# A change to a kernel

A Trainium2 kernel in raw Bass. Each change is traced through the code before it is run; then its result is given, and at the end why.

## The inputs

From the reference program:

~~~python
D_MODEL = 1024
BATCH = 1
SEQ = 512
DEPTH = 2
GRID_W = 64
CTX_LEN = 256
N_EVEN = (DEPTH + 1) // 2
N_ODD = DEPTH // 2
EPS = 1e-6
ROPE_THETA = 10000.0
CONV_K = 5
Q_BLOCK = 128
DN_HEADS = 8
DN_DK = 128
DN_DV = 128
DN_CHUNK = 64
SSD_HEADS = 16
SSD_HEAD_DIM = 64
SSD_GROUPS = 2
SSD_STATE = 128
SSD_CHUNK = 128
SSD_INNER = SSD_HEADS * SSD_HEAD_DIM
DA_HEADS = 8
DA_DIM = 64
MLA_HEADS = 8
MLA_Q_RANK = 512
MLA_KV_RANK = 256
MLA_NOPE = 128
MLA_ROPE = 64
MLA_V = 128
FFN_HIDDEN = ((8 * D_MODEL + 3 * 256 - 1) // (3 * 256)) * 256
DN_QK = DN_HEADS * DN_DK
DN_VW = DN_HEADS * DN_DV
SSD_BC = SSD_GROUPS * SSD_STATE
EV_CONV = 2 * DN_QK + DN_VW + SSD_INNER + 2 * SSD_BC
EV_GATE = DN_VW + SSD_INNER
EV_SMALL = 4 * DN_HEADS + 2 * SSD_HEADS
EV_IN = EV_CONV + EV_GATE + EV_SMALL
EV_CONV_SPLITS = [DN_QK, 2 * DN_QK, 2 * DN_QK + DN_VW, 2 * DN_QK + DN_VW + SSD_INNER, 2 * DN_QK + DN_VW + SSD_INNER + SSD_BC]
EV_MIX = DN_VW + SSD_INNER
DA_QK = DA_HEADS * 2 * DA_DIM
~~~

The reference program's inputs, by name, type and shape:

~~~text
x: float32 [1, 512, 1024]
c: float32 [1, 1024]
ctx: float32 [1, 256, 1024]
c_ctx: float32 [1024]
ada_w: float32 [2, 1024, 6144]
ada_b: float32 [2, 6144]
norm_mix: float32 [2, 1024]
norm_ffn: float32 [2, 1024]
ffn_w_in: float32 [2, 1024, 5632]
ffn_w_out: float32 [2, 2816, 1024]
ev_w_in: float32 [1, 1024, 6720]
ev_conv_w: float32 [1, 5, 4608]
ev_conv_b: float32 [1, 4608]
dn_a_log: float32 [1, 2, 8]
dn_dt_bias: float32 [1, 2, 8]
dn_norm: float32 [1, 128]
ssd_a_log: float32 [1, 2, 16]
ssd_dt_bias: float32 [1, 2, 16]
ssd_d: float32 [1, 16]
ssd_norm: float32 [1, 1024]
ev_w_out: float32 [1, 2048, 1024]
od_w_in: float32 [1, 1024, 3904]
da_q_norm: float32 [1, 64]
da_k_norm: float32 [1, 64]
da_lambda: float32 [1, 4, 64]
da_sub_norm: float32 [1, 128]
mla_q_a_norm: float32 [1, 512]
mla_w_uq: float32 [1, 512, 1536]
mla_kv_a_norm: float32 [1, 256]
mla_w_ukv: float32 [1, 256, 2048]
mla_q_norm: float32 [1, 192]
mla_k_norm: float32 [1, 192]
od_w_out: float32 [1, 2048, 1024]
~~~

## The kernel

This version passes the check below. Parts that the changes do not touch are left out, as marked.

~~~python
import math
from contextlib import ExitStack
import numpy as np
import concourse.bass as bass
from concourse import mybir
P = 128
D = 1024
KD = D // P
LAT = 512
CTX = 256
T = LAT + CTX
NT = T // P
# ... lines 13 to 41 left out
BS = 32
# ... lines 43 to 71 left out
def constants():
# ... lines 73 to 85 left out
    out[:, C_DIAG:C_DIAG + P] = (i[:, None] // BS) == (i[None, :] // BS)
# ... lines 87 to 96 left out
    table, slab, use, chunk = {}, 0, 0, 0
# ... lines 98 to 102 left out
            stages += [(f"fi{layer}{g}", n, 1), (f"fo{layer}{g}", 4, 1)]
    for name, n, wide in stages:
        table[name] = (slab, n, use, chunk)
        slab += n
        chunk += (2 * n if wide else n) - (name == "lat1")
        use += n if wide else n // 2
    return table
GROUPS = (8, 8, 6)
ATT_ORDER = (8, 9, 10, 0, 11, 1, 12, 2, 13, 3, 14, 4, 15, 5, 6, 7)
ORDER = ((4, 5, 0, 1, 2, 3), (5, 4, 3, 2, 1, 0))
INTRA = (4, 5, 0, 3, 1, 2)
SITEMS = ((0, 4), (0, 5), (1, 4), (1, 5), (0, 0), (0, 3), (0, 1), (0, 2), (1, 0), (1, 3), (1, 1), (1, 2))
SUNITS = {0: (0, 0), 1: (0, 1), 2: (1, 0), 3: (1, 1), 4: (0, 2), 6: (0, 3), 7: (0, 4), 8: (0, 5), 9: (1, 2), 10: (1, 3), 11: (1, 4),
          12: (1, 5)}
SFIN = {2: ((0, 4),), 3: ((0, 5),), 4: ((1, 4),), 5: ((1, 5),), 8: ((0, 1),), 9: ((0, 2),), 10: ((0, 0),), 11: ((0, 3),),
        12: ((1, 1), (1, 2)), 13: ((1, 3), (1, 0))}
HALVES = {1: ((0, LAT), (LAT, T)), 2: ((0, LAT), (LAT, T)), 3: ((0, CTX), (CTX, LAT))}
WHOLE = {1: 6, 2: 4, 3: 6}
SQUARED = {r: [(k, (0, 1)) for k in range(WHOLE[r])] + [(k, (x,)) for x in range(2) for k in range(WHOLE[r], KD)] for r in (1, 2, 3)}
SQUARED0 = {r: sum(len(SQUARED[x]) for x in range(1, r)) for r in (1, 2, 3)}
ADDED = {r: [(k, parts) for k, parts in SQUARED[r] if 0 < k < KD - 1] for r in (1, 2, 3)}
ADDED0 = {r: sum(len(ADDED[x]) for x in range(1, r)) for r in (1, 2, 3)}
# ... lines 125 to 131 stand in the diff
          "sd_gf": ("dn_gg", 10), "sd_e": ("dn_e", 12), "sd_rhs": ("dn_rhs", 24), "sd_rha": ("dn_sq", 4),
          "ss_sq": ("dn_orec", 12), "ss_ln": ("dn_oln", 12), "ss_root": ("dn_og", 12), "sd_high": ("dn_y6", 12),
          "sd_low": ("dn_ot", 12), "sd_cb": ("dn_at", 36), "sd_gm": ("dn_ke", 12), "sd_m": ("rec_acc", 12),
          "sd_yi": ("rec_sd", 16), "ss_t": ("rec_t", 20), "ss_acc": ("rec_o", 24), "ss_s": ("rec_s", 20),
          "ss_out": ("rec_r", 20), "ss_x": ("rec_vs", 20), "ss_sd": ("rec_m", 20), "ss_zm": ("rec_ob", 24),
          "sd_dte": ("rec_vn", 24), "ss_ecp": ("dn_x5", 12), "ss_ec": ("dn_xe5", 12), "x_back0": ("ld_dk", 32), "x_back1": ("ld_dq", 32),
          "at_x": ("un_rot", 21), "at_m": ("un_add", 21), "at_s": ("un_ss", 37), "at_r": ("un_rec", 37),
          "da_in0": ("consts_in", 16), "da_in1": ("small_in", 64), "ml_in0": ("mix_hi", 16), "ml_in1": ("lam_sum", 1),
          "at_w": ("un_root", 37), "at_p": ("un_raw", 37), "an_hi": ("la_hi", 6),
          "an_lo": ("la_lo", 6), "an_n": ("la_n", 6), "an_rec": ("la_rec", 2), "an_root": ("la_root", 2),
          "an_sq": ("la_sq", 6), "an_ss": ("la_ss", 6)}
def small_vectors(a):
    v = np.zeros((P, SMALL), np.float32)
    def put(col, src):
        src = np.asarray(src).reshape(-1, P)
        v[:, col:col + src.shape[0]] = src.T
    put(V_ADAB, a["ada_b"])
    put(V_NMIX, a["norm_mix"])
    put(V_NFFN, a["norm_ffn"])
    put(V_C, a["c"])
    put(V_CCTX, a["c_ctx"])
    put(V_CONVB, a["ev_conv_b"])
# ... lines 154 to 221 left out
def build(nc, a, out, scr):
# ... lines 223 to 228 left out
    def sig(name):
        name = SHARED[name][0] if name in SHARED else name
        if name not in table:
            table[name] = whole.enter_context(nc.semaphore(name))
        return table[name]
    def past(name):
        return SHARED[name][1] if name in SHARED else 0
    def tile(stack, name, shape, dt=f32):
        return stack.enter_context(nc.sbuf_tensor(name, [P] + shape, dt))
    with whole:
# ... lines 239 to 256 left out
        ps = whole.enter_context(nc.psum_tensor("ps", [P, 8, 512], f32))
# ... lines 258 to 319 left out
        with ExitStack() as st:
            TTs = tile(st, "TTs", [NT, 2, 4, P])
# ... lines 322 to 331 left out
            KE = tile(st, "KE", [NT, 4, P])
            KEsys = tile(st, "KEsys", [BS, BS])
            bpad, bsys = tile(st, "bpad", [2, BS]), tile(st, "bsys", [2, BS])
            bsc = tile(st, "bsc", [2, BS])
            ksm, krc, kcol, qcol = (tile(st, n, [BS]) for n in ("ksm", "krc", "kcol", "qcol"))
# ... lines 337 to 341 left out
            with ExitStack() as s3:
                Vall = tile(s3, "Vall", [2, BS, BS])
                Wall, WT0c = tile(s3, "Wall", [BS, BS]), tile(s3, "WT0c", [BS, BS])
            with ExitStack() as s3:
                X5 = [tile(s3, f"X5{j}", [4, BS]) for j in range(NT)]
                X6 = [tile(s3, f"X6{j}", [4, 64]) for j in range(2)]
# ... lines 348 to 350 left out
            KEc = Sall[:, :, :, :].rearrange("p d h n -> p (d h n)").rearrange("p (i s) -> p i s", s=BS)
            Bs = [banks(2 * d, 2, BS * BS).rearrange("p (i n) -> p i n", i=BS) for d in range(2)]
            Wc, WTc = (Wall[:, :, :], KEc), (WT0c[:, :, :], KEsys[:, :, :])
            dsq = TTs[:, 0:3, :, :, :].rearrange("p c d h n -> p (c d h n)").rearrange("p (h t) -> p h t", h=4)
            dout = ktok[:, :, :].rearrange("p c n -> p (c n)").rearrange("p (h t) -> p h t", h=4)
            oacc = dv[:, :, :].rearrange("p h t -> p (h t)").rearrange("p (c h n) -> p c h n", c=NT, h=4)
            R6 = dv[:, :, :].rearrange("p h t -> p (h t)")[:, 0:24 * 64].rearrange("p (s n) -> p s n", n=64)
# ... lines 358 to 380 left out
        das, dak, mkh, mkl, mqh, mql, mrs = ([place(f"{n}{j}", at + (b0, b1)[j], shape, f32r) for j in range(2)] for n, at, b0, b1, shape in (
# ... lines 382 to 408 left out
        def load_slab(sp, n, i):
            w = width(n, i)
            sp.wait_ge(sig("slab_lo"), 2 * i + n + 1)
            for x in range(2):
                h = slice(x * w // 2, (x + 1) * w // 2)
# ... lines 414 to 423 left out
        def hi_slab(act, n, i, before=None):
# ... lines 425 to 428 left out
            nc.scalar.activation(Wh[n % 2][:, 0:w], raw[n % 2][:, 0:w], ACT.Copy).then_inc(sig("slab_hi"), 1)
# ... lines 430 to 437 left out
        def product(pe, pair, use, lhs, rhs, k, w, m=P, order=None, ready=None, cols=None, done="gemm_done", span=None):
            if use is not None:
                pe.wait_ge(sig(f"gemm_evac{pair}"), use + 1)
            for s, c in enumerate(order or range(k)):
# ... lines 442 to 445 left out
                for b, at, t0, t1 in cols or ((0, 0, 0, min(w, 512)), (1, 0, 512, w)):
                    if t1 <= t0:
                        continue
                    o = ps[0:m, 2 * pair + b, at:at + t1 - t0]
# ... lines 450 to 537 left out
        def pe_fo_split(pe):
            n0, ns, u0, c0 = S["fo02"]
            first, n = sum(GROUPS[:2]), GROUPS[2]
            def chunk(k, j, **more):
# ... lines 542 to 548 left out
                at = (k % 2) * P
                product(pe, k % 2, lhs=lambda c: (lw[:, c, at:at + P], ll[:, c, at:at + P]),
# ... lines 551 to 607 left out
        def pe_setup(pe):
            pe.wait_ge(sig("ones_set"), 1)
            pe_norm(pe, 0, T)
            pe.wait_ge(sig("silu_c"), 1)
            def step(c):
# ... lines 613 to 618 left out
                for cc, (h, l) in enumerate(((wide(Wh[0]), wide(Wl[0])), (wide(gWh, KD, P), wide(gWl, KD, P)))):
# ... lines 620 to 625 left out
                    if c == KD - 1:
                        ins.then_inc(sig("gates_done" if cc else "gemm_done"), 1)
# ... lines 628 to 637 left out
            pe.wait_ge(sig("gate_rows"), 1)
# ... lines 639 to 668 left out
        def block32(x):
            return slice(BS * x, BS * x + BS)
        def pe_deltanet(pe, g):
            for q, c in enumerate(INTRA):
                tc = slice(c * P, (c + 1) * P)
# ... lines 674 to 686 left out
                ins.then_inc(sig("dn_kk"), 1)
            pe.wait_ge(sig("ld_dq"), 16 * g + 16)
            pe.wait_ge(sig("ld_dv"), 16 * g + 16)
            for q, c in enumerate(INTRA):
                tc = slice(c * P, (c + 1) * P)
                if q:
                    pe.wait_ge(sig("dn_qc"), 6 * g + q)
                for h in range(4):
                    ins = nc.tensor.matmul(ps[:, 4, h * P:(h + 1) * P], dk[:, h, tc], dq[:, h, tc], start=True, stop=True)
                ins.then_inc(sig("dn_qk"), 1)
                if q:
                    pe.wait_ge(sig("dn_kv"), 12 * g + 2 * q)
                for b, src in ((6, dk), (7, dv)):
                    for h in range(4):
                        ins = nc.tensor.transpose(ps[:, b, h * P:(h + 1) * P], src[:, h, tc], ident)
                ins.then_inc(sig("dn_tr"), 1)
            pe.wait_ge(sig("dn_sq"), 2 * g + 2)
            pe.wait_ge(sig("dn_qc"), 6 * g + 6)
            for c in range(NT):
                for h in range(4):
                    ins = nc.tensor.matmul(ps[:, 4, 2 * (4 * c + h):2 * (4 * c + h) + 2], dsq[:, h, c * P:(c + 1) * P], ones[:, 0:2],
# ... lines 708 to 722 stand in the diff
                if q >= 2:
                    pe.wait_ge(sig("dn_ye5"), 6 * g + q - 1)
                for h in range(4):
                    for a in range(4):
                        nc.tensor.matmul(ps[block32(a ^ 1), b, h * BS:(h + 1) * BS], X5[q][block32(a), h, :],
                                         WTc[1 - a % 2][block32(a), :, 4 * c + h], start=True, stop=True)
                    for d, a in ((0, 1), (1, 2)):
                        ins = nc.tensor.matmul(ps[block32(a), b - 2, h * BS:(h + 1) * BS], WTc[d][block32(a), :, 4 * c + h],
# ... lines 731 to 744 stand in the diff
                if q >= 2:
                    pe.wait_ge(sig("dn_tt"), 6 * g + q - 1)
                for h in range(4):
                    for d in range(2):
                        near, away = slice(64 * d, 64 * d + 64), slice(64 - 64 * d, 128 - 64 * d)
                        ins = nc.tensor.matmul(ps[near, 2 + q % 2, h * 64:(h + 1) * 64], X6[q % 2][away, h, :],
                                               TTs[away, c, d, h, away], start=True, stop=True)
                ins.then_inc(sig("dn_y6"), 1)
            pe.wait_ge(sig("dn_w"), past("dn_w") + 3 * g + 3)
            pe.wait_ge(sig("dn_kv"), 12 * g + 12)
# ... lines 755 to 762 stand in the diff
                    pe.wait_ge(sig("dn_tx1"), past("dn_tx1") + g + 1)
                if s >= 2:
                    corner(s - 2, INTRA[s - 2])
            pe.wait_ge(sig("dn_tt"), 6 * g + 6)
            def turned(f):
                pe.wait_ge(sig("dn_on"), 6 * g + f + 1)
                if f >= 2:
                    pe.wait_ge(sig("dn_og"), 6 * g + f - 1)
                for h in range(4):
                    ins = nc.tensor.transpose(ps[:, 6 + f % 2, h * P:(h + 1) * P], oacc[:, FINAL[f][0], h, :], ident)
                ins.then_inc(sig("dn_ot"), 1)
            for k in range(NT):
                cs = [ORDER[d][k] for d in range(2)]
                if k:
                    for bank, src, name in ((0, dk, "rec_ks"), (2, dq, "rec_qs")):
                        for d in range(2):
                            tc = slice(cs[d] * P, (cs[d] + 1) * P)
                            pe.wait_ge(sig("rec_s"), 10 * g + 2 * (k - 1) + d + 1)
                            if k > 1 and bank == 2:
                                pe.wait_ge(sig("rec_t"), 10 * g + 2 * (k - 2) + d + 1)
                            for h in range(4):
                                ins = nc.tensor.matmul(ps[:, bank + d, h * P:(h + 1) * P], src[:, h, tc], Sst[d][:, h, :],
                                                       start=True, stop=True)
                            ins.then_inc(sig(name), 1)
                for d in range(2):
# ... lines 788 to 791 left out
                    for h in range(4):
                        ins = nc.tensor.matmul(ps[:, 4 + d, h * P:(h + 1) * P], TTs[:, cs[d], d, h, :], r[:, h, :],
# ... lines 794 to 805 left out
                for d in range(2):
                    pe.wait_ge(sig("rec_vn"), 12 * g + 2 * k + d + 1)
                    pe.wait_ge(sig("dn_at"), 18 * g + 3 * INTRA.index(cs[d]) + 3)
# ... lines 809 to 841 left out
        def scol(j, c, d, g, h0=0, n=8):
            at = 16 + 16 * d + 8 * g + h0
            return gcol[:, j, c, at:at + n]
        def pe_ssd(pe):
            def turned(n):
                g, c = SITEMS[n]
                tc = slice(c * P, (c + 1) * P)
# ... lines 849 to 874 left out
            def within(n):
# ... lines 876 to 880 left out
                for h in range(8):
                    half = slice(64 * (h % 2), 64 * (h % 2) + 64)
# ... lines 883 to 885 left out
            def read(slot, d):
# ... lines 887 to 890 left out
                tc = slice(c * P, (c + 1) * P)
# ... lines 892 to 899 left out
            def spread(slot, d):
# ... lines 901 to 904 left out
                tc = slice(c * P, (c + 1) * P)
# ... lines 906 to 910 left out
                for j in range(4):
                    at = 16 * g + 8 * d + 2 * j
                    ins = nc.tensor.matmul(ps[:, 6, j * P:(j + 1) * P], heads_of[0:64, 64 * at:64 * at + P],
# ... lines 914 to 989 left out
        def latent(t, k):
            at = LAT * min(k, 4) + T * max(k - 4, 0)
            return t[:, at:at + (LAT if k < 4 else T)]
# ... lines 993 to 1067 left out
        def pe_attention(pe):
            def scores(i, n):
# ... lines 1070 to 1078 left out
                for b, t0, t1, bank, c in four:
                    tq = slice(x * P, (x + 1) * P) if kind == "da" else slice((2 * x + b) * P, (2 * x + b + 1) * P)
# ... lines 1081 to 1086 left out
                    for y, (q, k) in enumerate(terms):
                        ins = nc.tensor.matmul(ps[:, bank, c:c + t1 - t0], q, k, start=(y == 0 and (b, t0) != (0, 512)),
                                               stop=(y == len(terms) - 1), skip_group_check=True)
# ... lines 1090 to 1181 left out
        def act_sums(act, r, w, wides, ready=None, weights=None):
# ... lines 1183 to 1196 left out
            nc.scalar.activation(rstd[:, 0:w], banks(6, 2, w), ACT.Ln, scale=1.0 / D, bias=epsc[:, 0:1]).then_inc(sig("rstd_ln"), 1)
            act.wait_ge(sig("rstd_ln"), r + 1)
            nc.scalar.activation(rstd[:, 0:w], rstd[:, 0:w], ACT.Exp, scale=-0.5).then_inc(sig("rstd_done"), 1)
        def act_high(act, r, w, layer, part, k):
# ... lines 1201 to 1206 left out
            if k % 2:
                ins.then_inc(sig("mdl_shift"), 1)
                act.wait_ge(sig("mdl_shift"), 4 * r + k // 2 + 1)
                ins = nc.scalar.activation(Hh[:, k, 0:w], x[:, 0:w], ACT.Copy)
# ... lines 1211 to 1221 left out
        def act_root(act, r, x):
            t0, t1 = HALVES[r][x]
            act.wait_ge(sig("nq_ss"), 2 * (r - 1) + x + 1)
            nc.scalar.activation(nrs[:, t0:t1], ps[:, 6 + x, 0:t1 - t0], ACT.Ln, scale=1.0 / D, bias=epsc[:, 0:1]).then_inc(sig("nq_ln"), 1)
            act.wait_ge(sig("nq_ln"), 2 * (r - 1) + x + 1)
            nc.scalar.activation(nrs[:, t0:t1], nrs[:, t0:t1], ACT.Exp, scale=-0.5).then_inc(sig("nq_rs"), 1)
# ... lines 1228 to 1290 left out
        def act_in0(act, gates):
            n0, ns, u0, c0 = S["in0"]
            def copy_out(i, jj, cc):
                act.wait_ge(sig("gemm_done"), 4 * i + c0 + 2 * jj + cc + 1)
                act.wait_ge(sig("conv_step"), 16 * i + 4 * (2 * jj + cc) + 4)
                nc.scalar.activation(ubuf[cc][:, 2:514], ps[:, 2 * cc, :], ACT.Copy)
                nc.scalar.activation(ubuf[cc][:, 516:772], ps[:, 2 * cc + 1, 0:256], ACT.Copy)\
# ... lines 1298 to 1301 left out
                nc.scalar.activation(ybuf[cc][:, 0:770], ubuf[cc][:, 0:770], ACT.Copy, scale=vec[:, ds(V_TAP + m, 1)])\
# ... lines 1303 to 1312 left out
            def conv_body(i, gates=None):
# ... lines 1314 to 1317 left out
                if gates:
                    act.wait_ge(sig("small_in"), 48)
                    nc.scalar.activation(sil[:, :, :], sil[:, :, :], ACT.Silu).then_inc(sig("silu_c"), 1)
# ... lines 1321 to 1332 left out
            def gate_body(i, last, taken=False):
                for jj in range(2):
                    if not (last and jj == 1) and not (taken and jj == 0):
                        hi_slab(act, n0 + 18 + jj + 1, i, before=4 * i + c0 + 36 + 2 * jj)
                    for cc in range(2):
                        if last and jj == 1 and cc == 1:
                            act.wait_ge(sig("cum_ready"), 6)
                            for j in (2, 3, 4):
                                nc.scalar.activation(gcol[:, j, :, :], gcol[:, j, :, :], ACT.Exp).then_inc(sig("cum_exp"), 1)
# ... lines 1342 to 1351 left out
        def act_deltanet(act, g):
            def diagonal(q, c):
                act.wait_ge(sig("dn_ke"), 6 * g + q + 1)
                for a in range(2):
                    ins = nc.scalar.activation(KEc[block32(a), :, 4 * c:4 * c + 4].rearrange("p i s -> p s i"),
                                               KE[block32(a), c, :, block32(a)], ACT.Copy)
                ins.then_inc(sig("dn_kc"), 1)
            nc.scalar.preload_act_table_set("natural_log_exp_and_others")
            for q, c in enumerate(INTRA):
                act.wait_ge(sig("dn_d"), 6 * g + q + 1)
                nc.scalar.activation(ATs[:, c, 0, :, :].rearrange("p h n -> p (h n)"), ps[:, q % 2, :], ACT.Exp).then_inc(sig("dn_e"), 1)
                if q:
                    diagonal(q - 1, INTRA[q - 1])
            diagonal(NT - 1, INTRA[NT - 1])
            def taken(q, c):
                act.wait_ge(sig("dn_qk"), past("dn_qk") + 6 * g + q + 1)
                nc.scalar.activation(ATs[:, c, 1, :, :].rearrange("p h n -> p (h n)"), ps[:, 4, :], ACT.Copy)\
                    .then_inc(sig("dn_qc"), 1)
                act.wait_ge(sig("dn_tr"), 6 * g + q + 1)
                nc.scalar.activation(ktok[:, c, :], ps[:, 6, :], ACT.Copy).then_inc(sig("dn_kv"), 1)
            def scaled_values(c):
                for h in range(4):
                    ins = nc.scalar.activation(vtok[:, c, h * P:(h + 1) * P], ps[:, 7, h * P:(h + 1) * P], ACT.Copy,
                                               scale=kcol[:, 4 * c + h:4 * c + h + 1])
                ins.then_inc(sig("dn_kv"), 1)
            taken(0, INTRA[0])
            act.wait_ge(sig("dn_sv"), past("dn_sv") + SV * g + 5)
            act.wait_ge(sig("dn_z"), past("dn_z") + 4 * g + 2)
            nc.scalar.activation(Vall[:, :, :, :].rearrange("p d i n -> p d (i n)")[:, :, 0:BS * BS:BS + 1], bsc[:, :, :], ACT.Copy)\
                .then_inc(sig("dn_sv"), 1)
            act.wait_ge(sig("dn_ks"), past("dn_ks") + g + 1)
            nc.scalar.activation(kcol[:, :], kcol[:, :], ACT.Ln).then_inc(sig("dn_kr"), 1)
            act.wait_ge(sig("dn_kr"), past("dn_kr") + 2 * g + 1)
            nc.scalar.activation(kcol[:, :], kcol[:, :], ACT.Exp, scale=0.5).then_inc(sig("dn_kr"), 1)
            act.wait_ge(sig("dn_kr"), past("dn_kr") + 2 * g + 2)
            scaled_values(INTRA[0])
            act.wait_ge(sig("ld_dq"), 16 * g + 16)
            for x in range(2):
                nc.scalar.activation(dsq[:, 2 * x:2 * x + 2, :].rearrange("p h t -> p (h t)"),
                                     dq[:, 2 * x:2 * x + 2, :].rearrange("p h t -> p (h t)"), ACT.Square).then_inc(sig("dn_sq"), 1)
                if x == 0:
                    taken(1, INTRA[1])
                    scaled_values(INTRA[1])
            for q in range(2, NT):
                taken(q, INTRA[q])
                scaled_values(INTRA[q])
            act.wait_ge(sig("dn_ss"), g + 1)
            nc.scalar.activation(qcol[:, 0:24], ps[:, 4, 0:48:2], ACT.Copy).then_inc(sig("dn_qs"), 1)
            act.wait_ge(sig("dn_w"), past("dn_w") + 3 * g + 3)
            for q in range(NT):
# ... lines 1402 to 1427 stand in the diff
                for h in range(4):
                    ins = nc.scalar.activation(xjunk[:, f % 2, h, :], oacc[:, c, h, :], ACT.Square, accum_out=osum[:, c, h:h + 1])
                ins.then_inc(sig("dn_osum"), 1)
            def rooted(f):
                c = FINAL[f][0]
                if f < 2:
                    act.wait_ge(sig("dn_osum"), 6 * g + f + 1)
                    act.wait_ge(sig("dn_qe"), 2 * g + 1)
                    for h in range(4):
                        ins = nc.scalar.activation(osum[:, c, h:h + 1], osum[:, c, h:h + 1], ACT.Ln, scale=1.0 / P,
                                                   bias=qcol[:, 4 * c + h:4 * c + h + 1])
                    ins.then_inc(sig("dn_oln"), 1)
                else:
                    act.wait_ge(sig("dn_oq"), past("dn_oq") + 4 * g + f - 1)
                    nc.scalar.activation(osum[:, c, :], osum[:, c, :], ACT.Ln, scale=1.0 / P).then_inc(sig("dn_oln"), 1)
                act.wait_ge(sig("dn_oln"), 6 * g + f + 1)
                nc.scalar.activation(orst[:, c, :], osum[:, c, :], ACT.Exp, scale=-0.5).then_inc(sig("dn_orec"), 1)
            def scaled(f):
                c = FINAL[f][0]
                act.wait_ge(sig("dn_orec"), 6 * g + f + 1)
                if f == 4:
                    act.wait_ge(sig("dn_on"), 6 * g + 4)
                for h in range(4):
                    ins = nc.scalar.activation(oacc[:, c, h, :], oacc[:, c, h, :], ACT.Copy, scale=orst[:, c, h:h + 1])
                ins.then_inc(sig("dn_on"), 1)
            for k in range(NT):
# ... lines 1454 to 1456 left out
                for d in range(2):
# ... lines 1458 to 1461 left out
                    nc.scalar.activation(vn[d][:, :, :].rearrange("p h n -> p (h n)"), ps[:, 4 + d, :], ACT.Copy).then_inc(sig("rec_vn"), 1)
                if k:
                    for d in range(2):
# ... lines 1465 to 1467 left out
                        for h in range(4):
                            ins = nc.scalar.activation(to[d][:, h, :], ps[:, 2 + d, h * P:(h + 1) * P], ACT.Copy,
                                                       scale=dgg[2][:, d, c, h:h + 1])
# ... lines 1471 to 1479 left out
        def act_ssd(act):
            def taken(n):
                g, c = SITEMS[n]
                act.wait_ge(sig("sd_tr"), past("sd_tr") + 2 * n + 1)
                nc.scalar.activation(xtok[:, g, c, :], ps[:, 0, :], ACT.Copy).then_inc(sig("sd_tok"), 1)
            def taken_b(n):
                g, c = SITEMS[n]
                act.wait_ge(sig("sd_tr"), past("sd_tr") + 2 * n + 2)
                nc.scalar.activation(Btok[:, g, c, :], ps[:, 0, 0:P], ACT.Copy).then_inc(sig("sd_tok"), 1)
            def mask(n):
# ... lines 1490 to 1492 left out
                for h in range(4):
                    ins = nc.scalar.activation(srhs[(4 * n + 3) % 8][:, h, :], tri[1], ACT.Copy, scale=scol(0, c, 1, g, 4 + h, 1))
                ins.then_inc(sig("sd_rha"), 1)
            def forward(n):
# ... lines 1497 to 1500 left out
                for h in range(8):
                    ins = nc.scalar.activation(GM[n % 3][:, h, :], cbf[:, :], ACT.Copy, scale=dts[:, c, 8 * g + h:8 * g + h + 1])
# ... lines 1503 to 1513 left out
            def rooted(x):
# ... lines 1515 to 1518 left out
                nc.scalar.activation(srs[n % 2], ps[:, sum_bank(n), 0:P], ACT.Ln, scale=1.0 / 512,
                                     bias=epsc[:, 0:1]).then_inc(sig("ss_ln"), 1)
                act.wait_ge(sig("ss_ln"), past("ss_ln") + n + 1)
                nc.scalar.activation(srs[n % 2], srs[n % 2], ACT.Exp, scale=-0.5).then_inc(sig("ss_root"), 1)
            def spread(slot, d):
# ... lines 1524 to 1532 left out
                nc.scalar.activation(ecs[n % 2][:, :], ps[:, 6, :], ACT.Copy).then_inc(sig("ss_ec"), 1)
            def mixed_high(c):
# ... lines 1535 to 1541 left out
                nc.scalar.activation(MhL[:, (c + 8) % 16, :], lat, ACT.Copy)
                nc.scalar.activation(MhC[:, c, :], ctx, ACT.Copy).then_inc(sig("mix_hi"), 1)
# ... lines 1544 to 1547 left out
            nc.scalar.activation(grows[0:64, :], banks(5, 2, T)[0:64, :], ACT.Copy).then_inc(sig("sd_high"), 1)
# ... lines 1549 to 1594 left out
        def act_late(act, name, i, jj):
# ... lines 1596 to 1598 left out
            act.wait_ge(sig("late_c"), past("late_c") + 2)
# ... lines 1600 to 1604 left out
        def act_ffn(act, layer, w):
            for grp, n in enumerate(GROUPS):
                name = f"fi{layer}{grp}"
                def hidden(i, jj, u0):
# ... lines 1609 to 1612 left out
                    nc.scalar.activation(Gh[:, ds(2 * i + jj, 1), 0:w], hdb[jj][:, 0:w].unsqueeze(1), ACT.Copy)\
# ... lines 1614 to 1619 left out
                    else:
                        act.wait_ge(sig("small_in"), 64)
                        for x in range(2):
                            nc.scalar.activation(banks(4 + 2 * x, 2, D), adl[:, x, :], ACT.Silu).then_inc(sig("late_c"), 1)
# ... lines 1624 to 1629 left out
        def act_attention(act):
            def exps(i, n):
# ... lines 1632 to 1635 left out
                for x in range(2):
                    ins = nc.scalar.activation(prb[n % 3][:, x, :], banks(b0, 3, 2 * T)[:, x * T:(x + 1) * T], ACT.Exp,
                                               bias=st[:, x:x + 1], scale=(64 if kind == "da" else 192) ** -0.5,
                                               accum_out=st[:, 2 + x:3 + x])
                ins.then_inc(sig("at_e"), 1)
            def copied(i, n, j):
                g, w = group_first(n) + j, len(groups_of(n)[j])
                act.wait_ge(sig("at_tr"), past("at_tr") + 28 * i + g + 9)
                nc.scalar.activation(pT[g % 4][:, 0:w, :].rearrange("p k n -> p (k n)"), ps[:, 6, 0:w * P], ACT.Copy)\
                    .then_inc(sig("at_pt"), 1)
            def taken(i, n):
# ... lines 1647 to 1649 left out
                nc.scalar.activation(att[:, ds(2 * i + (hh if kind == "da" else 8 + hh), 1), c:c + w], ps[:, 7:8, 0:w], ACT.Copy)\
# ... lines 1651 to 1671 left out
        def scalar_program(act):
# ... lines 1673 to 1677 left out
            nc.scalar.activation(csil[:, :, 0:2], vec[:, V_C:V_C + 16].rearrange("p (x k) -> p k x", x=2), ACT.Silu).then_inc(sig("silu_c"), 1)
            act_sums(act, 0, T, 0, ready=lambda k: act.wait_ge(sig(f"x_in{k // 2}"), 16), weights=lambda: hi_slab(act, 0, 0))
            act.wait_ge(sig("graw_in"), 16)
            nc.scalar.activation(gWh[:, :], graw[:, :], ACT.Copy).then_inc(sig("gate_hi"), 1)
# ... lines 1682 to 1684 left out
            act.wait_ge(sig("gates_done"), 1)
            nc.scalar.activation(grow[0:64, :], pairbank(1, T)[0:64, :], ACT.Copy).then_inc(sig("gate_rows"), 1)
            def gates():
                act.wait_ge(sig("gate_step"), 3)
                nc.scalar.activation(bet[:, :, :], gts[:, :, 0:16], ACT.Exp, scale=-1.0).then_inc(sig("gate_exp"), 1)
# ... lines 1690 to 1709 left out
            for s in range(10):
                if s < 8:
# ... lines 1712 to 1714 left out
                    nc.scalar.activation(Ah[:, 8 + s, :], att[:, 8 + s, :], ACT.Copy).then_inc(sig("an_hi"), 1)
                if 0 < s < 9:
# ... lines 1717 to 1720 left out
                    nc.scalar.activation(ar, ps[:, 4 + (s - 1) % 2, :], ACT.Ln, scale=1.0 / P, bias=epsc[:, 0:1]).then_inc(sig("an_root"), 1)
                    act.wait_ge(sig("an_root"), past("an_root") + s)
                    nc.scalar.activation(ar, ar, ACT.Exp, scale=-0.5).then_inc(sig("an_rec"), 1)
                if s >= 2:
                    act.wait_ge(sig("an_n"), past("an_n") + s - 1)
                    nc.scalar.activation(Ah[:, s - 2, :], att[:, s - 2, :], ACT.Copy).then_inc(sig("an_hi"), 1)
# ... lines 1727 to 1740 left out
        def act_qkv1(act):
            def taken(x):
# ... lines 1743 to 1745 left out
                if kind == "latent":
                    nc.scalar.activation(latent(Lr, m), pairbank(cc, w), ACT.Copy).then_inc(sig("la_sq"), 1)
                else:
                    e = STORED.index(x)
                    stored_free(act, e)
                    ins = nc.scalar.activation(ebuf[e % 4][:, 0:w], pairbank(cc, w), ACT.Copy)
# ... lines 1752 to 1761 left out
            def rooted(x):
# ... lines 1763 to 1772 left out
                nc.scalar.activation(rs, banks(6, 2, w), ACT.Ln, scale=1.0 / (UNITS[m][2] if unit else 512 if m == 3 else 256),
                                     bias=epsc[:, 0:1]).then_inc(sig("un_root" if unit else "la_root"), 1)
                rooted_by(act, y)
                nc.scalar.activation(rs, rs, ACT.Exp, scale=-0.5).then_inc(sig("un_rec" if unit else "la_rec"), 1)
            def unit_high(x):
# ... lines 1778 to 1782 left out
                nc.scalar.activation(uh[m % 2][:, 0:w], ebuf[e % 4][:, 0:w], ACT.Copy).then_inc(sig("un_hi"), 1)
            def latent_high(k):
                act.wait_ge(sig("la_n"), k + 1)
                nc.scalar.activation(latent(Lh, k), latent(Lr, k), ACT.Copy).then_inc(sig("la_hi"), 1)
# ... lines 1787 to 1820 left out
        def masked(pool, g, x):
# ... lines 1822 to 1824 left out
            nc.gpsimd.tensor_tensor(rhs[x % 8][:, :, :], tri[d].unsqueeze(1).broadcast_to([P, 4, P]),
                                    dgg[0][:, d, INTRA[q], :].unsqueeze(2).broadcast_to([P, 4, P]), ALU.mult)\
                .then_inc(sig("dn_rhs"), 1)
        def pool_deltanet(pool, g):
            if g:
                phase_begin(pool, 2)
            pool.wait_ge(sig("cum_exp"), 3)
            for j in (0, 2, 3, 4):
                nc.gpsimd.tensor_copy(dgg[j][:, :, :, :],
                                      gcol[:, j, :, 0:16].rearrange("p c (d x) -> p d c x", d=2)[:, :, :, ds(4 * g, 4)])\
                    .then_inc(sig("dn_gg"), 1)
                if j == 0:
                    pool.wait_ge(sig("dn_gg"), 5 * g + 1)
                    for x in range(4):
                        masked(pool, g, x)
            if not g:
                phase_begin(pool, 1)
                for e in (0, 1):
                    pool.wait_ge(sig(f"store{e}"), 32 * 27)
            nc.gpsimd.tensor_copy(bpad[:, :, 0:24].rearrange("p d (c x) -> p d c x", c=NT),
                                  bet[:, :, :].rearrange("p c (d x) -> p d c x", d=2)[:, :, :, ds(4 * g, 4)]).then_inc(sig("dn_gg"), 1)
            nc.gpsimd.memset(bpad[:, :, 24:32], 0.0)
            nc.gpsimd.memset(KEc[:, :, 24:32], 0.0).then_inc(sig("dn_z"), 1)
            for x in range(4, 12):
                masked(pool, g, x)
            pool.wait_ge(sig("dn_d"), 6 * g + 6)
            nc.gpsimd.memset(Vall[:, :, :, :].rearrange("p d i n -> p (d i n)"), 0.0).then_inc(sig("dn_z"), 1)
# ... lines 1852 to 1858 stand in the diff
                pool.wait_ge(sig("dn_qc"), 6 * g + q + 1)
                pool.wait_ge(sig("dn_ke"), 6 * g + q + 1)
                nc.gpsimd.tensor_tensor(ATs[:, c, 1, :, :], ATs[:, c, 1, :, :], ATs[:, c, 0, :, :], ALU.mult).then_inc(sig("dn_at"), 1)
                pool.wait_ge(sig("dn_at"), 18 * g + 3 * q + 1)
                for d in range(2):
                    nc.gpsimd.tensor_tensor(ATs[:, c, d, :, :], ATs[:, c, 1, :, :], tri[d].unsqueeze(1).broadcast_to([P, 4, P]), ALU.mult)\
                        .then_inc(sig("dn_at"), 1)
            pool.wait_ge(sig("dn_qs"), g + 1)
            nc.gpsimd.tensor_scalar(qcol[:, 0:24], qcol[:, 0:24], EPS, P * EPS, ALU.add, ALU.mult).then_inc(sig("dn_qe"), 1)
            pool.wait_ge(sig("dn_qe"), 2 * g + 1)
            pool.wait_ge(sig("dn_ks"), past("dn_ks") + g + 1)
            nc.gpsimd.tensor_scalar(ksm[:, 0:24], qcol[:, 0:24], float(P), None, ALU.mult).then_inc(sig("dn_qe"), 1)
            pool.wait_ge(sig("dn_w"), past("dn_w") + 3 * g + 3)
            for c in INTRA:
                nc.gpsimd.tensor_tensor(TTs[:, c, 0, :, :].rearrange("p h (b n) -> p h b n", b=4),
                                        WT0c[:, :, 4 * c:4 * c + 4].rearrange("p n s -> p s n").unsqueeze(2).broadcast_to([P, 4, 4, BS]),
                                        diag.rearrange("p (b n) -> p b n", b=4).unsqueeze(1).broadcast_to([P, 4, 4, BS]), ALU.mult)\
                    .then_inc(sig("dn_tx0"), 1)
            for k in range(NT):
                for d in range(2):
                    c = ORDER[d][k]
                    if 0 < k < NT - 1:
# ... lines 1881 to 1908 left out
        def pool_ssd(pool):
# ... lines 1910 to 1925 left out
            def scaled(slot, d):
# ... lines 1927 to 1933 left out
                at = 16 * d + 8 * g
                nc.gpsimd.tensor_tensor(sxs[g][d][:, :].rearrange("p (h n) -> p h n", h=8),
                                        xtok[:, g, c, :].rearrange("p (h n) -> p h n", h=8),
                                        dte[:, c, at:at + 8].unsqueeze(2).broadcast_to([P, 8, 64]), ALU.mult).then_inc(sig("ss_x"), 1)
# ... lines 1938 to 1962 left out
        def gpsimd_program(pool):
# ... lines 1964 to 1969 left out
            pool.wait_ge(sig("gate_hi"), 1)
# ... lines 1971 to 2070 left out
        def dve_late(dve, name, i, jj):
# ... lines 2072 to 2086 left out
            at = slice(0, 2) if per == 2 else slice(jj, jj + 1)
            nc.vector.tensor_tensor(mod[:, 0:two, ds(u + 2 * ADA_IN0, per)], macc[:, 0:two, at],
# ... lines 2089 to 2141 left out
        def dve_in0(dve):
# ... lines 2143 to 2151 left out
            def first(r):
                if r == 2:
                    dve.wait_ge(sig("silu_c"), 2)
# ... lines 2155 to 2166 left out
        def dve_deltanet(dve, g):
            sv = past("dn_sv") + SV * g
            dve.wait_ge(sig("dn_gg"), 5 * g + 5)
            dve.wait_ge(sig("dn_z"), past("dn_z") + 4 * g + 1)
            nc.vector.transpose(bsys[:, :, :], bpad[:, :, :]).then_inc(sig("dn_sv"), 1)
            for q, c in enumerate(INTRA):
                dve.wait_ge(sig("dn_e"), 6 * g + q + 1)
                dve.wait_ge(sig("dn_kk"), 6 * g + q + 1)
                nc.vector.tensor_tensor(KE[:, c, :, :], ps[:, 2 + q % 2, :].rearrange("p (h n) -> p h n", h=4), ATs[:, c, 0, :, :], ALU.mult)\
                    .then_inc(sig("dn_ke"), 1)
                dve.wait_ge(sig("dn_ke"), 6 * g + q + 1)
                for a in (2, 3):
                    ins = nc.vector.tensor_copy(KEc[block32(a), :, 4 * c:4 * c + 4].rearrange("p i s -> p s i"),
                                                KE[block32(a), c, :, block32(a)])
# ... lines 2181 to 2186 left out
            nc.vector.tensor_scalar(ksm[:, :], KEsys[:, :, :].rearrange("p i n -> p (i n)")[:, 0:BS * BS:BS + 1], EPS, None, ALU.add)\
# ... lines 2188 to 2191 left out
            nc.vector.tensor_tensor(bsc[:, :, :], bsys[:, :, :], krc[:, :].unsqueeze(1).broadcast_to([P, 2, BS]), ALU.mult)\
                .then_inc(sig("dn_sv"), 1)
            nc.vector.transpose(kcol[:, :], ksm[:, :]).then_inc(sig("dn_ks"), 1)
            dve.wait_ge(sig("dn_sv"), sv + 5)
            for d in range(2):
                nc.vector.tensor_tensor(Bs[d], KEsys[:, :, :], bsc[:, d, :].unsqueeze(2).broadcast_to([P, BS, BS]), ALU.mult)\
                    .then_inc(sig("dn_sv"), 1)
            dve.wait_ge(sig("dn_sv"), sv + 8)
            for j in range(BS - 1):
                n = BS - 1 - j
                spans = ((slice(j + 1, BS), slice(j, j + 1), slice(0, j + 1)), (slice(0, n), slice(n, n + 1), slice(n, BS)))
                held = [ps[:, 5, 256 * d:256 * d + n * (j + 1)].rearrange("p (i n) -> p i n", n=j + 1) for d in range(2)]
                for d, (rows, pivot, cols) in enumerate(spans):
                    if j:
                        dve.wait_ge(sig("dn_sv"), sv + 4 * j + 7 + d)
                    nc.vector.tensor_tensor(held[d], Bs[d][:, rows, pivot].broadcast_to([P, n, j + 1]),
                                            V[d][:, pivot, cols].broadcast_to([P, n, j + 1]), ALU.mult).then_inc(sig("dn_sv"), 1)
                for d, (rows, pivot, cols) in enumerate(spans):
                    dve.wait_ge(sig("dn_sv"), sv + 4 * j + 9 + d)
                    nc.vector.tensor_tensor(V[d][:, rows, cols], V[d][:, rows, cols], held[d], ALU.subtract).then_inc(sig("dn_sv"), 1)
            dve.wait_ge(sig("dn_sv"), sv + 8 + 4 * (BS - 1))
            for d in range(2):
                nc.vector.transpose(Wc[d], V[d].rearrange("p i n -> p n i")).then_inc(sig("dn_w"), 1)
            for d in range(2):
                ins = nc.vector.transpose(WTc[d], V[d])
            ins.then_inc(sig("dn_w"), 1)
            for q, c in enumerate(INTRA):
# ... lines 2219 to 2236 stand in the diff
                return ps[:, b, :].rearrange("p (h n) -> p h n", h=4)
            def gated(f):
                c = FINAL[f][0]
                dve.wait_ge(sig("dn_ot"), 6 * g + f + 1)
                nc.vector.scalar_tensor_tensor(dout[:, :, c * P:(c + 1) * P], bank(6 + f % 2), vec[:, V_DNN:V_DNN + 1],
                                               zbuf[:, :, c * P:(c + 1) * P], ALU.mult, ALU.mult).then_inc(sig("dn_og"), 1)
            seen, seen_twice = set(), set()
            dve.wait_ge(sig("dn_kv"), 12 * g + 12)
            for k in range(NT):
                cs = [ORDER[d][k] for d in range(2)]
                for d in range(2):
                    c = cs[d]
                    if k:
                        dve.wait_ge(sig("rec_ks"), 10 * g + 2 * (k - 1) + d + 1)
                        nc.vector.tensor_tensor(bank(d), bank(d), bc(2, d, c), ALU.mult).then_inc(sig("rec_m"), 1)
                        dve.wait_ge(sig("rec_m"), 10 * g + 2 * (k - 1) + d + 1)
                        nc.vector.tensor_tensor(rr[d][:, :, :], vtok[:, c, :].rearrange("p (h n) -> p h n", h=4), bank(d),
                                                ALU.subtract).then_inc(sig("rec_r"), 1)
                for d in range(2):
                    if k < NT - 1:
                        dve.wait_ge(sig("rec_su"), 10 * g + 2 * k + d + 1)
                        if k:
# ... lines 2259 to 2301 left out
        def dve_ssd(dve):
# ... lines 2303 to 2362 left out
            def finished(x):
                n, (g, c) = FINS.index(x), x
                tc = slice(c * P, (c + 1) * P)
# ... lines 2366 to 2373 left out
            def mixed_low(c):
# ... lines 2375 to 2377 left out
                else:
                    g = c // 4 - 2
                    dve.wait_ge(sig("ss_out"), past("ss_out") + max(n + 1 for n, x in enumerate(FINS) if x[0] == g))
                    lat, ctx, ll, lc = (t[g][:, c % 4, w] for t in (sz, szl) for w in (slice(0, LAT), slice(LAT, T)))
# ... lines 2382 to 2698 left out
        def sync_program(sp):
# ... lines 2700 to 2731 left out
            for g in range(2):
# ... lines 2733 to 2744 left out
                sp.wait_ge(sig("dn_tt"), 6 * g + 6)
# ... lines 2746 to 2922 left out
~~~

## The check

Each version is built for the chip and then run in the instruction-level simulator with its race detector on. The run must end, and the outputs must be finite and agree with the reference within bounds. A version can fail by a data race, a semaphore race, a deadlock, NaN or inf, wrong values, a read of memory that it has not written, or a refusal by the build. The simulator fills memory that was never written with NaN and refuses most reads of bytes that still belong to an earlier tile.

## Change 1, to the kernel above

~~~diff
--- before.py
+++ after.py
@@ -125,7 +125,7 @@
 SPLIT0 = {r: sum(KD - WHOLE[x] for x in range(1, r)) for r in (1, 2, 3)}
 NORM_OF = {1: (0, 3, V_NFFN), 2: (1, 0, V_NMIX + 8), 3: (1, 3, V_NFFN + 8)}
 SHARED = {"dn_oq": ("graw_in", 16), "out_done": ("x_in0", 16), "kr_in": ("x_in2", 16), "un_hi": ("rstd_ln", 1), "un_lo": ("rstd_done", 1), "uh0": ("sd_in0", 48), "uh1": ("sd_in1", 48), "dn_z": ("gate_exp", 4), "dn_w": ("edges", 6),
-          "dn_r6": ("gate_hi", 1), "dn_tx0": ("silu_c", 2), "late_c": ("gate_hi", 3), "dn_tx1": ("gate_rows", 1), "dn_qk": ("gates_done", 1),
+          "dn_r6": ("gate_hi", 1), "dn_tx0": ("silu_c", 2), "late_c": ("gate_hi", 13), "dn_tx1": ("gate_rows", 1), "dn_qk": ("gates_done", 1),
           "dn_kc": ("gate_turned", 1), "dn_sv": ("gate_step", 26), "dn_ks": ("gate_lo", 1), "dn_kr": ("lam_step", 1),
           "sd_tr": ("dn_tr", 12), "sd_d": ("dn_d", 12), "sd_y": ("dn_kk", 12), "ss_ch": ("rec_ks", 20),
           "ss_su": ("rec_su", 20), "ss_ssum": ("dn_ss", 2), "sd_turn": ("dn_x6", 12), "sd_bc": ("dn_y5", 12), "sd_tok": ("dn_kv", 24),
@@ -708,15 +708,13 @@
                                            start=True, stop=True)
             ins.then_inc(sig("dn_ss"), 1)
             pe.wait_ge(sig("dn_qs"), g + 1)
-            for d in range(2):
-                pe.wait_ge(sig("dn_w"), past("dn_w") + 3 * g + d + 1)
-                for q, c in enumerate(INTRA):
-                    for h in range(4):
-                        for a in (d, d + 2):
-                            ins = nc.tensor.matmul(ps[block32(a ^ 1), q, h * BS:(h + 1) * BS], KE[block32(a), c, h, block32(a ^ 1)],
-                                                   Wc[d][block32(a), :, 4 * c + h], start=True, stop=True)
-                    if d:
-                        ins.then_inc(sig("dn_x5"), 1)
+            pe.wait_ge(sig("dn_w"), past("dn_w") + 3 * g + 2)
+            for q, c in enumerate(INTRA):
+                for h in range(4):
+                    for a in range(4):
+                        ins = nc.tensor.matmul(ps[block32(a ^ 1), q, h * BS:(h + 1) * BS], KE[block32(a), c, h, block32(a ^ 1)],
+                                               Wc[a % 2][block32(a), :, 4 * c + h], start=True, stop=True)
+                ins.then_inc(sig("dn_x5"), 1)
             def couple(q, c):
                 b = 6 + q % 2
                 pe.wait_ge(sig("dn_xe5"), 6 * g + min(q + 5, 6))
@@ -731,14 +729,20 @@
                                                X5[q][block32(a), h, :], start=True, stop=True)
                 ins.then_inc(sig("dn_y5"), 1)
             def far(q, c):
-                pe.wait_ge(sig("dn_ye5"), 6 * g + q + 1)
                 if q >= 2:
                     pe.wait_ge(sig("dn_xe6"), 6 * g + q - 1)
                 for h in range(4):
-                    for d in range(2):
-                        near, away = slice(64 * d, 64 * d + 64), slice(64 - 64 * d, 128 - 64 * d)
-                        ins = nc.tensor.matmul(ps[away, q % 2, h * 64:(h + 1) * 64], KE[near, c, h, away], R6[near, 4 * c + h, :],
-                                               start=True, stop=True)
+                    for a in range(4):
+                        away = slice(64 - a // 2 * 64, 128 - a // 2 * 64)
+                        at = h * 64 + a % 2 * BS
+                        nc.tensor.matmul(ps[away, q % 2, at:at + BS], KE[block32(a), c, h, away], Wc[a // 2][block32(a), :, 4 * c + h],
+                                         start=(h == 0 and a % 2 == 0), stop=False, skip_group_check=True)
+                pe.wait_ge(sig("dn_r6"), past("dn_r6") + 6 * g + q + 1)
+                for h in range(4):
+                    for a in (1, 2):
+                        away = slice(64 - a // 2 * 64, 128 - a // 2 * 64)
+                        ins = nc.tensor.matmul(ps[away, q % 2, h * 64 + (a - 1) * BS:h * 64 + a * BS], KE[block32(a), c, h, away],
+                                               R6[block32(a), 4 * c + h, (a - 1) * BS:a * BS], start=False, stop=True, skip_group_check=True)
                 ins.then_inc(sig("dn_x6"), 1)
             def corner(q, c):
                 pe.wait_ge(sig("dn_xe6"), 6 * g + q + 1)
@@ -755,8 +759,6 @@
             for s in range(NT + 2):
                 if s < NT:
                     couple(s, INTRA[s])
-                if s == 1:
-                    pe.wait_ge(sig("dn_r6"), past("dn_r6") + g + 1)
                 if 0 < s <= NT:
                     far(s - 1, INTRA[s - 1])
                 if s == 2:
@@ -1402,26 +1404,33 @@
                 act.wait_ge(sig("dn_x5"), 6 * g + q + 1)
                 nc.scalar.activation(X5[q][:, :, :].rearrange("p h n -> p (h n)"), ps[:, q, 0:128], ACT.Copy, scale=-1.0)\
                     .then_inc(sig("dn_xe5"), 1)
+            def inverses(a):
+                return nc.scalar.activation(TTs[block32(a), :, 1, :, block32(a)],
+                                            WTc[1][block32(a), :, 0:24].rearrange("p n (c h) -> p c h n", c=NT), ACT.Copy)
+            def far_taken(q):
+                act.wait_ge(sig("dn_x6"), 6 * g + q + 1)
+                if q >= 2:
+                    act.wait_ge(sig("dn_y6"), 6 * g + q - 1)
+                nc.scalar.activation(X6[q % 2][:, :, :].rearrange("p h n -> p (h n)"), ps[:, q % 2, 0:256], ACT.Copy, scale=-1.0)\
+                    .then_inc(sig("dn_xe6"), 1)
+            def corner_taken(q, c):
+                act.wait_ge(sig("dn_y6"), 6 * g + q + 1)
+                for d in range(2):
+                    near, away = slice(64 * d, 64 * d + 64), slice(64 - 64 * d, 128 - 64 * d)
+                    ins = nc.scalar.activation(TTs[near, c, d, :, away], ps[near, 2 + q % 2, 0:256].rearrange("p (h n) -> p h n", h=4),
+                                               ACT.Copy)
+                ins.then_inc(sig("dn_tt"), 1)
             act.wait_ge(sig("dn_z"), past("dn_z") + 4 * g + 4)
-            for a in range(4):
-                ins = nc.scalar.activation(R6[block32(a), :, block32(a % 2)],
-                                           Wc[a // 2][block32(a), :, 0:24].rearrange("p n s -> p s n"), ACT.Copy)
-            ins.then_inc(sig("dn_r6"), 1)
-            for s in range(NT + 1):
-                if s < NT:
-                    act.wait_ge(sig("dn_x6"), 6 * g + s + 1)
-                    if s >= 2:
-                        act.wait_ge(sig("dn_y6"), 6 * g + s - 1)
-                    nc.scalar.activation(X6[s % 2][:, :, :].rearrange("p h n -> p (h n)"), ps[:, s % 2, 0:256], ACT.Copy, scale=-1.0)\
-                        .then_inc(sig("dn_xe6"), 1)
-                if s:
-                    q, c = s - 1, INTRA[s - 1]
-                    act.wait_ge(sig("dn_y6"), 6 * g + q + 1)
-                    for d in range(2):
-                        near, away = slice(64 * d, 64 * d + 64), slice(64 - 64 * d, 128 - 64 * d)
-                        ins = nc.scalar.activation(TTs[near, c, d, :, away], ps[near, 2 + q % 2, 0:256].rearrange("p (h n) -> p h n", h=4),
-                                                   ACT.Copy)
-                    ins.then_inc(sig("dn_tt"), 1)
+            inverses(0)
+            inverses(1)
+            far_taken(0)
+            inverses(2)
+            far_taken(1)
+            inverses(3).then_inc(sig("dn_tx1"), 1)
+            for q, c in enumerate(INTRA):
+                corner_taken(q, c)
+                if q + 2 < NT:
+                    far_taken(q + 2)
             def summed(f):
                 c, k, d = FINAL[f]
                 act.wait_ge(sig("rec_o"), 12 * g + 2 * k + d + 1)
@@ -1852,7 +1861,6 @@
             for q, c in enumerate(INTRA):
                 if q == 3:
                     pool.wait_ge(sig("dn_tr"), 6 * g + 6)
-                    nc.gpsimd.memset(R6, 0.0)
                 if q == 4:
                     pool.wait_ge(sig("dn_ss"), g + 1)
                     nc.gpsimd.memset(TTs[:, :, 1, :, :], 0.0).then_inc(sig("dn_z"), 2)
@@ -2219,18 +2227,13 @@
                 dve.wait_ge(sig("dn_y5"), 6 * g + q + 1)
                 if q == 0:
                     dve.wait_ge(sig("dn_z"), past("dn_z") + 4 * g + 4)
+                yt, y = (ps[:, b + q % 2, 0:128].rearrange("p (h n) -> p h n", h=4) for b in (6, 4))
+                nc.vector.tensor_copy(R6[block32(1), 4 * c:4 * c + 4, 0:BS], y[block32(1), :, :])
+                nc.vector.tensor_copy(R6[block32(2), 4 * c:4 * c + 4, BS:64], y[block32(2), :, :]).then_inc(sig("dn_r6"), 1)
                 dve.wait_ge(sig("dn_tx0"), past("dn_tx0") + 6 * g + q + 1)
-                yt, y = (ps[:, b + q % 2, 0:128].rearrange("p (h n) -> p h n", h=4) for b in (6, 4))
                 for a in range(4):
-                    nc.vector.tensor_copy(TTs[block32(a), c, a % 2, :, block32(a ^ 1)], yt[block32(a), :, :])
-                nc.vector.tensor_copy(R6[block32(1), 4 * c:4 * c + 4, 0:BS], y[block32(1), :, :])
-                nc.vector.tensor_copy(R6[block32(2), 4 * c:4 * c + 4, BS:64], y[block32(2), :, :]).then_inc(sig("dn_ye5"), 1)
-                if q == 1:
-                    dve.wait_ge(sig("dn_w"), past("dn_w") + 3 * g + 3)
-                    for a in range(4):
-                        ins = nc.vector.tensor_copy(TTs[block32(a), :, 1, :, block32(a)],
-                                                    WTc[1][block32(a), :, 0:24].rearrange("p n (c h) -> p c h n", c=NT))
-                    ins.then_inc(sig("dn_tx1"), 1)
+                    ins = nc.vector.tensor_copy(TTs[block32(a), c, a % 2, :, block32(a ^ 1)], yt[block32(a), :, :])
+                ins.then_inc(sig("dn_ye5"), 1)
             def bc(j, d, c):
                 return dgg[j][:, d, c, :].unsqueeze(2).broadcast_to([P, 4, P])
             def bank(b):
~~~

### Trace

1. Hunks, in order.
- `SHARED`: `late_c` base on `gate_hi` goes from 3 to 13.
- PE x5: one wait `3 * g + 2`, then four blocks per chunk from `Wc[a % 2]` into banks 0 to 5, one `dn_x5` each.
- `far`: loses the `dn_ye5` wait. It reads `KE` and `Wc` into bank `q % 2`, waits for `dn_r6` at `6 * g + q + 1`, then adds two products from `R6`.
- PE loop: the old `dn_r6` wait goes.
- ACT: no fill of `R6`. `inverses(a)` writes `TTs[.., 1, ..]` diagonal blocks and raises `dn_tx1`; X6 and corner copies keep their order.
- Pool: `memset(R6, 0.0)` goes.
- DVE: `R6` copies come first with `dn_r6`; the `TTs` copies follow `dn_tx0` with `dn_ye5`; the inverse block goes.

2. Do the counts on `gate_hi` add up? Its setup part is 1. Old `dn_r6` gave 1 per g, so 1 + 2 = 3. Now DVE gives 6 per g, so 1 + 12 = 13. The `late_c` base is 13. The `dn_r6` waits run 2..7 for g = 0 and 8..13 for g = 1. `dn_tx1` still gets 1 per g, now from ACT. Settled.

3. Is x5 safe with one wait? DVE raises `dn_w` at `Wc[0]`, `Wc[1]` and after both `WTc`. The value `3g + 2` covers both `Wc`. Banks 0 to 3 held `Bs` and bank 5 held `held`, both last used by DVE before those transposes. Bank 4 was read by ACT, covered by the `dn_qs` wait. `couple` reads `WTc` only after the kept wait `3 * g + 3`. Nothing is wrong here.

4. Does `far` give the same numbers? Old columns 0:32 of partitions 64:128 were KE[b0]ᵀ·Wc[0][b0] + KE[b1]ᵀ·y. New: a = 0 writes columns 0:32, a = 1 writes 32:64, and the later a = 1 product adds KE[b1]ᵀ·R6[b1, 0:32] to columns 0:32. For partitions 0:64, a = 3 writes 32:64 and the later a = 2 product adds to 32:64. The terms match. The zero parts of `R6` are no longer read, so the dropped memset feeds nobody.

5. Do the flags hold? At h = 0, a = 0 starts bank `q % 2` on quadrants 2 and 3, and a = 2 starts it on quadrants 0 and 1. All other columns find clear bits and overwrite; the `R6` products then find set bits and add. This agrees with the Trainium skill's PSUM page on `first_mm`. The values are right if the writes do not meet.

6. Do they meet? a = 0 uses rows 0:32 and a = 1 rows 32:64, and both write partitions 64:128 of one bank back to back. The PSUM page says different row tiles may not write one bank × quadrant at the same time, and that software must keep them apart. The old form used one 64-row operand per output half. This is a chip hazard; whether the simulator flags it is not shown.

7. Is `R6` safe to write? It lies over `dv`. DVE waits for `dn_y5`, raised by PE after its transposes of `dv`, and for `dn_z` at q = 0. PE reads it after `dn_r6` at q + 1. Both copies precede that increment on DVE's FIFO. Ordered.

8. Are the ACT inverses safe? ACT holds `dn_w` at `3g + 3` (source `KEsys`) and `dn_z` at `4g + 4` (memset of `TTs[:, :, 1]`). The blocks are rows a, columns a; DVE writes rows a, columns a ^ 1. Disjoint. `dn_tx1` is awaited by PE before corner(0). `Wc[0]` is `Wall`, whose stack's memory is reused by a later stack that opens with `X5` and `X6`. These take 768 + 512 = 1280 floats, inside `Vall`'s 2048; the tiles at lines 348 to 350 are left out, so no claim is made about them.

9. Can the new order lock? ACT: far_taken(0), far_taken(1), `dn_tx1`, corner_taken(0), far_taken(2). PE at s = 2: couple(2) needs `dn_ye5` 1, far(1) needs `dn_r6` 2, then `dn_tx1` and corner(0). far_taken(1) needs only x6 = 2, raised before that wait. At s = 3, far(2) needs `dn_xe6` 1, already there. DVE needs `dn_tx0`, raised by Pool with no wait on these. No cycle in the printed lines.

10. Who now orders DVE's `TTs` copies before `corner`? Corner reads `TTs[away, c, d, h, away]`. For d = 0 that is rows and columns 64:128 of plane 0, which includes row block 2, column block 3, written by DVE with a = 2. The diagonal blocks of plane 0 come from Pool under `dn_tx0`. Formerly `far(q)` waited `dn_ye5` at q + 1, after the copies. Now `dn_r6` comes before `dve.wait_ge(sig("dn_tx0"), ...)` and before the copies, so it says nothing about them.

11. Trips for g = 0. At s = 2, couple(2) waits `dn_ye5` ≥ 1 and corner(0) needs 1: covered. At s = 3, couple(3) waits ≥ 2 and corner(1) needs 2: covered. At s = 5, couple(5) waits ≥ 4 and corner(3) needs 4: covered. At s = 6 couple is skipped; far(5) waits `dn_r6` for q = 5, whose copies follow the q = 4 `TTs` copies on DVE's FIFO, so corner(4) leans only on queue order. At s = 7 neither couple nor far runs; corner(5) waits `dn_xe6` ≥ 6 and `dn_tt` ≥ 4.

12. Does another chain close corner(5)? `dn_xe6` 6 is far_taken(5) on ACT, which waits `dn_x6` 6 and `dn_y6` 4. `dn_x6` 6 comes from far(5), which waited `dn_r6` for q = 5, before that chunk's copies. `dn_tt` 4 comes from corner_taken(3), which leads back to chunk 3. No ACT line waits `dn_ye5` or `dn_tx0`. Thus DVE's four q = 5 copies into `TTs[.., 2, ..]` (INTRA[5] = 2), and Pool's sixth `dn_tx0` write, are unordered with PE's corner(5) read.

13. The same gap reaches ACT: `corner_taken(5)` writes `TTs[near, 2, 0, :, away]`, inside the plane Pool's sixth write fills whole. Formerly `dn_ye5` 6 carried that order to PE and on to ACT; now nothing does.

14. Weighing: counts, arithmetic, flags and progress hold. The missing order at corner(5) is present on every schedule as an absent edge, and a race detector should name it in the first g pass, whatever the timing happens to be. The row-tile overlap in step 6 would fall under the same heading. Wrong values are a weaker possibility, since the late copies may land in time. The forecast is a data race on `TTs`.

Verdict before the run: it fails with a data race (chance of passing: 6 in 100).

### Result

The version failed with a data race.

~~~text
PsumBankConflict: PSUM bank conflict (core 0): PE WRITE(ps) and the earlier PE WRITE(ps) both use PSUM bank 0, partitions 64-95, and nothing orders them: the earlier instruction is PE instruction #2927 and engine PE is only synchronized with PE instructions through #2878. PSUM collision: two Tensor Engine matmuls from different row tiles (stationary operands at SBUF partitions 0 and 32, tiling mode 32x64) write the same PSUM bank quadrant (partitions 64-127 and 64-127) without ordering. The PE array runs different row tiles of one tiling mode concurrently; on trn2 this is NRT error 1004 (PSUM_COLLISION) at 4 or more fp32 columns per matmul and silently wrong sums at 1-2 columns.
Prior Instruction I-11974 :  PE Matmult out=[dt.float32@ps_set+262144:[[4096, 64], [1, 32]]] in=[dt.float32@Wall_set+16:[[1024, 32], [32, 32]], dt.float32@KE_set+2112:[[3072, 32], [1, 64]]] start_tensor_calc=True stop_tensor_calc=False tile_size=(32, 64) tile_position=(0, 64) 
Current Instruction I-11975 :  PE Matmult out=[dt.float32@ps_set+262176:[[4096, 64], [1, 32]]] in=[dt.float32@Wall_set+32784:[[1024, 32], [32, 32]], dt.float32@KE_set+100416:[[3072, 32], [1, 64]]] start_tensor_calc=False stop_tensor_calc=False tile_size=(32, 64) tile_position=(32, 64) 
~~~

## Trying a fix

The message names I-11974 and I-11975, both on PE. The first has `Wall_set+16` as moving operand, row tile 0, and writes bank 0 at partitions 64-127. The second has `Wall_set+32784`, row tile 32, and writes the same partitions 32 columns on. These are `far` at h = 0 with a = 0 and a = 1, as step 6 found. The new `for a in range(4)` set it off, and a = 2, 3 and the `R6` products repeat it; queue order is not enough. A repair must make PE wait between the row tiles of one output half. Doing a = 0, 3 first and a = 1, 2 after needs a single wait per chunk, for which `dn_x6` can count a second increment. Steps 10 to 13 also found `corner(5)` without order after `dn_ye5`; that wait goes into `corner`.

~~~diff
--- before.py
+++ after.py
@@ -129,5 +129,5 @@
           "dn_kc": ("gate_turned", 1), "dn_sv": ("gate_step", 26), "dn_ks": ("gate_lo", 1), "dn_kr": ("lam_step", 1),
           "sd_tr": ("dn_tr", 12), "sd_d": ("dn_d", 12), "sd_y": ("dn_kk", 12), "ss_ch": ("rec_ks", 20),
-          "ss_su": ("rec_su", 20), "ss_ssum": ("dn_ss", 2), "sd_turn": ("dn_x6", 12), "sd_bc": ("dn_y5", 12), "sd_tok": ("dn_kv", 24),
+          "ss_su": ("rec_su", 20), "ss_ssum": ("dn_ss", 2), "sd_turn": ("dn_x6", 24), "sd_bc": ("dn_y5", 12), "sd_tok": ("dn_kv", 24),
           "sd_gf": ("dn_gg", 10), "sd_e": ("dn_e", 12), "sd_rhs": ("dn_rhs", 24), "sd_rha": ("dn_sq", 4),
           "ss_sq": ("dn_orec", 12), "ss_ln": ("dn_oln", 12), "ss_root": ("dn_og", 12), "sd_high": ("dn_y6", 12),
@@ -732,10 +732,15 @@
                 if q >= 2:
                     pe.wait_ge(sig("dn_xe6"), 6 * g + q - 1)
-                for h in range(4):
-                    for a in range(4):
-                        away = slice(64 - a // 2 * 64, 128 - a // 2 * 64)
-                        at = h * 64 + a % 2 * BS
-                        nc.tensor.matmul(ps[away, q % 2, at:at + BS], KE[block32(a), c, h, away], Wc[a // 2][block32(a), :, 4 * c + h],
-                                         start=(h == 0 and a % 2 == 0), stop=False, skip_group_check=True)
+                for outer, blocks in ((True, (0, 3)), (False, (1, 2))):
+                    for h in range(4):
+                        for a in blocks:
+                            away = slice(64 - a // 2 * 64, 128 - a // 2 * 64)
+                            at = h * 64 + a % 2 * BS
+                            ins = nc.tensor.matmul(ps[away, q % 2, at:at + BS], KE[block32(a), c, h, away],
+                                                   Wc[a // 2][block32(a), :, 4 * c + h], start=(outer and h == 0),
+                                                   stop=(not outer), skip_group_check=True)
+                    if outer:
+                        ins.then_inc(sig("dn_x6"), 1)
+                        pe.wait_ge(sig("dn_x6"), 12 * g + 2 * q + 1)
                 pe.wait_ge(sig("dn_r6"), past("dn_r6") + 6 * g + q + 1)
                 for h in range(4):
@@ -746,4 +751,5 @@
                 ins.then_inc(sig("dn_x6"), 1)
             def corner(q, c):
+                pe.wait_ge(sig("dn_ye5"), 6 * g + q + 1)
                 pe.wait_ge(sig("dn_xe6"), 6 * g + q + 1)
                 if q >= 2:
@@ -1409,5 +1415,5 @@
                                             WTc[1][block32(a), :, 0:24].rearrange("p n (c h) -> p c h n", c=NT), ACT.Copy)
             def far_taken(q):
-                act.wait_ge(sig("dn_x6"), 6 * g + q + 1)
+                act.wait_ge(sig("dn_x6"), 12 * g + 2 * q + 2)
                 if q >= 2:
                     act.wait_ge(sig("dn_y6"), 6 * g + q - 1)
~~~

Each output half now meets its second row tile only after the first has completed. Blocks 0 and 3 clear both halves, blocks 1 and 2 overwrite fresh columns, and the `R6` products add to written ones. `dn_x6` ends at 24, the new base of `sd_turn`. The `dn_ye5` wait closes chunk 5 without a cycle. Risks: a left-out wait on `dn_x6`, or a left-out tile over `Wall` written while `far` still reads it. Passing is the likelier outcome. Chance of passing: 77 in 100.

The patched version passed the check.

The run confirms the order between row tiles, the doubled `dn_x6` counts and the base 24; it was not run on a chip. The patch cures the fault and keeps the early `far` products and the dropped memset. It gives up the overlap of blocks 0 and 3 with blocks 1 and 2 in a chunk. A wait on PE is not the only repair, as "must" above has it: the 64-row operand of the old `far` also keeps two row tiles from writing one output half. The `dn_ye5` wait in `corner` was not tested alone. No other printed place shows the slip.

## Why change 1 failed

The deciding rule is on the Trainium skill's PSUM page: TensorE writes from different row tiles may not meet in one bank × quadrant, and software must keep them apart. Before the change, one 64-row operand over `KE[near, c, h, away]` served each output half. For `corner(5)` the rule is that a read needs a wait after the write; the old wait on `dn_ye5` in `far` gave it. The page and the message give error 1004 for such a write on a chip.

The trace in hindsight. The outcome was forecast, but reached mainly by another cause. Step 6 described the reported pair exactly and left open "whether the simulator flags it". The result settles that.

Step 14 is false in its ranking. It made the forecast "a data race on `TTs`" and put the overlap second. The message names the `ps` conflict, met at the first `far`, before any corner.

The gap of steps 10 to 13 follows from the printed lines: `corner(5)` needs `dn_ye5` at 6, DVE raises it, and no printed wait before `corner(5)` covers it. No run shows it. The patched version does not have it, since `corner` gained `pe.wait_ge(sig("dn_ye5"), 6 * g + q + 1)`.

The counts in steps 2, 8 and 11 recompute. Step 8 left the tiles of unseen lines open; the patched version still reads `Wall` in `far`, and its check passed.

To carry over. When a matmul over 64 rows is split into 32-row operands that accumulate in or sit beside each other in one PSUM bank, list row tile, bank and output quadrant for every pair of matmuls that has no wait between them for the first to have completed, neighbours or not. PE program order and disjoint columns do not separate different row tiles of one tiling mode that write one bank × quadrant; different quadrants or different banks do.
